# A change to a kernel

A Trainium2 kernel in raw Bass. Each change is traced through the code before it is run; then its result is given, and at the end why.

## The inputs

From the reference program:

~~~python
D_MODEL = 1024
BATCH = 1
SEQ = 512
DEPTH = 2
DEC_BATCH = 1
DEC_SEQ = 32
PAST_LEN = 256
CHUNK = 64
N_META = 16
A_HEADS = 8
A_NOPE = 64
A_ROPE = 32
A_V = 64
A_LORA = 256
ROPE_THETA = 10000.0
B_QHEADS = 8
B_KVHEADS = 2
B_G = B_QHEADS // B_KVHEADS
B_HD = 64
B_WINDOW = 128
B_WCHUNKS = B_WINDOW // CHUNK
C_HEADS = 4
C_DK = 128
C_DV = 256
C_LOWRANK = 16
C_TAU = 16.0
C_BLOCK = 16
D_FF = 4 * D_MODEL
N_BRANCH = 3
Q_BLOCK = 128
EPS = 1e-6
NEG = -1e30
SPLITS = (A_HEADS * A_NOPE, A_HEADS * A_ROPE, A_LORA, A_ROPE,
          B_QHEADS * B_HD, B_KVHEADS * B_HD, B_KVHEADS * B_HD,
          C_HEADS * C_DK, C_HEADS * C_DK, C_HEADS * C_DV, C_LOWRANK, C_HEADS * C_DV,
          N_BRANCH * D_MODEL)
D_IN = sum(SPLITS)
kernel_name = 'hybrid_mla_swa_gla_stream_step'
_drawn_inputs = setup_inputs
def setup_inputs(seed: int = 0) -> dict:
    key = jax.random.key(seed)
    ks = iter(jax.random.split(key, 32))
    def nrm(shape, scale=1.0):
        return scale * jax.random.normal(next(ks), shape, jnp.float32)
    def gain(shape):
        return 1.0 + 0.05 * jax.random.normal(next(ks), shape, jnp.float32)
    win = min(B_WINDOW, PAST_LEN)
    return {
        'x_prompt': nrm((BATCH, SEQ, D_MODEL)),
        'x_sample': nrm((DEC_BATCH, DEC_SEQ, D_MODEL)),
        'cache_A_ckv': nrm((DEPTH, DEC_BATCH, PAST_LEN, A_LORA)),
        'cache_A_krope': nrm((DEPTH, DEC_BATCH, PAST_LEN, A_ROPE)),
        'cache_A_meta_ckv': nrm((DEPTH, DEC_BATCH, N_META, A_LORA)),
        'cache_A_meta_krope': nrm((DEPTH, DEC_BATCH, N_META, A_ROPE)),
        'cache_B_k': nrm((DEPTH, DEC_BATCH, win, B_KVHEADS, B_HD)),
        'cache_B_v': nrm((DEPTH, DEC_BATCH, win, B_KVHEADS, B_HD)),
        'cache_B_meta_k': nrm((DEPTH, DEC_BATCH, N_META, B_KVHEADS, B_HD)),
        'cache_B_meta_v': nrm((DEPTH, DEC_BATCH, N_META, B_KVHEADS, B_HD)),
        'state_C': nrm((DEPTH, DEC_BATCH, C_HEADS, C_DK, C_DV), 0.5),
        'meta_tokens': nrm((N_META, D_MODEL)),
        'g_pre_mix': gain((DEPTH, D_MODEL)),
        'w_in': nrm((DEPTH, D_MODEL, D_IN), D_MODEL ** -0.5),
        'g_kv': gain((DEPTH, A_LORA)),
        'w_uk': nrm((DEPTH, A_LORA, A_HEADS, A_NOPE), A_LORA ** -0.5),
        'w_uv': nrm((DEPTH, A_LORA, A_HEADS, A_V), A_LORA ** -0.5),
        'b_sinks': nrm((DEPTH, B_QHEADS), 0.5),
        'w_alpha': nrm((DEPTH, C_LOWRANK, C_HEADS * C_DK), C_LOWRANK ** -0.5),
        'b_alpha': nrm((DEPTH, C_HEADS * C_DK), 0.1),
        'g_gla': gain((DEPTH, C_DV)),
        'w_up_a': nrm((DEPTH, A_HEADS * A_V, D_MODEL), (A_HEADS * A_V) ** -0.5),
        'w_up_b': nrm((DEPTH, B_QHEADS * B_HD, D_MODEL), (B_QHEADS * B_HD) ** -0.5),
        'w_up_c': nrm((DEPTH, C_HEADS * C_DV, D_MODEL), (C_HEADS * C_DV) ** -0.5),
        'w_out': nrm((DEPTH, D_MODEL, D_MODEL), D_MODEL ** -0.5),
        'g_post_mix': gain((DEPTH, D_MODEL)),
        'g_pre_mlp': gain((DEPTH, D_MODEL)),
        'w_ff1': nrm((DEPTH, D_MODEL, D_FF), D_MODEL ** -0.5),
        'w_ff2': nrm((DEPTH, D_FF, D_MODEL), D_FF ** -0.5),
        'g_post_mlp': gain((DEPTH, D_MODEL)),
    }
def setup_inputs(seed=0):
    import zlib
    import numpy as np
    out = dict(_drawn_inputs(seed))
    spreads = {}
    factors = {'b_sinks': 8.0}
    for name, (base, spread) in spreads.items():
        noise = np.random.default_rng([zlib.crc32(name.encode()), seed]).standard_normal(out[name].shape)
        drawn = base * np.exp(spread * noise) if base else spread * noise
        out[name] = jnp.asarray(drawn.astype(out[name].dtype))
    for name, factor in factors.items():
        out[name] = (out[name] * factor).astype(out[name].dtype)
    return out
~~~

## The kernel

This version passes the check below. Parts that the changes do not touch are left out, as marked.

~~~python
import concourse.bass as bass
from concourse import mybir
from contextlib import ExitStack
import numpy as np
F32 = mybir.dt.float32
F32R = mybir.dt.float32r
ALU = mybir.AluOpType
ACT = mybir.ActivationFunctionType
AX = mybir.AxisListType
P = 128
D = 1024
KD = D // P
SEQ, META, DEC = 512, 16, 32
T = SEQ + META + DEC
HALF = T // 2
DEPTH = 2
CHUNK = 64
PAST = 256
LORA, KL = 256, 2
A_HEADS, A_NOPE, A_ROPE, A_V = 8, 64, 32, 64
B_HEADS, B_KV, B_HD = 8, 2, 64
B_G = B_HEADS // B_KV
WIN = 128
# ... lines 24 to 29 left out
META0, SAMP0 = SEQ, SEQ + META
MIXED = META + DEC
CKEYS = PAST + META
NBLK = T // BLK
K_META, K_FRAME = CKEYS + META + DEC, CKEYS + 2 * META + DEC
KCOLS = K_FRAME + SEQ
# ... lines 36 to 81 left out
        self.count = {e: 0 for e in ("pe", "act", "dve", "pool")}
        self.known = known
        self.seen = {}
    def done(self, engine, name=None):
        self.count[engine] += 1
        if name is not None:
            assert (engine, name) not in self.seen, name
            self.seen[engine, name] = self.count[engine]
        return 1
# ... lines 91 to 94 left out
def build(nc, io, known):
    st = Steps(known)
    ctx = ExitStack()
    with ctx:
# ... lines 99 to 110 left out
        row = 4 * T
# ... lines 112 to 143 left out
        def c_(name, rows=P):
            a, w = CONST[name]
            return const[0:rows, a:a + w]
# ... lines 147 to 151 left out
        def wt(name, shape, dt=F32, off=None):
# ... lines 153 to 157 left out
        kra, _ = wt("kra", [P, T])
        keep = wk["next"]
        state, _ = wt("state", [P, 8, C_DV])
        amat, _ = wt("amat", [P, T])
        ktok, _ = wt("ktok", [P, 6, 128])
        ebl = [wt(f"ebl{i}", [P, T])[0] for i in range(2)]
        cproj = [wt(f"cproj{i}", [P, 6, T])[0] for i in range(2)]
        kend, _ = wt("kend", [P, T])
        bcum = [wt(f"bcum{i}", [P, T])[0] for i in range(2)]
        zlog, _ = wt("zlog", [P, T])
        ztmp, _ = wt("ztmp", [P, T])
        lsig, _ = wt("lsig", [P, T])
        level, _ = wt("level", [P, 2 * SEQ + (SEQ + DEC) + 3 * T + HALF])
# ... lines 171 to 181 left out
        q_cat = at("q_cat", [P, A_HEADS, T], F32, keep)
        oa_raw = at("oa_raw", [P, 4, 2, T], F32, keep)[:, :, 0, :]
        oa_lo = at("oa_lo", [P, 4, 2, T], F32R, keep)[:, :, 0, :]
        oa_hi = at("oa_hi", [P, 4, 2, T], F32R, keep)[:, :, 1, :]
        wk["next"] = keep + 8 * row
        k_cat, k_off = wt("k_cat", [P, A_HEADS, KCOLS])
        qr = at("qr", [P, 2, T], F32, k_off + 6 * 4 * KCOLS)
        qcos = at("qcos", [P, T], F32, k_off + 4 * 4 * KCOLS)
        ckv, _ = wt("ckv", [P, KL, T])
        cct = at("cct", [P, KL, CKEYS], F32, r_x + 4 * row)
        va, _ = wt("va", [P, 4, 512])
        va_48, _ = wt("va_48", [P, 512])
        va_mix, va_cm = va_48[0:MIXED, :], va_48[64:64 + META, :]
        va_c, _ = wt("va_c", [P, 2, 512])
        p_off = wk["next"]
        prob = [wt(f"prob{i}", [P, 1056])[0] for i in range(2)]
# ... lines 198 to 200 left out
        ptf, _ = wt("ptf", [P, 2, 512])
        ptm, _ = wt("ptm", [META, 256])
        stat, _ = wt("stat", [P, 2, 24])
# ... lines 204 to 211 left out
        kb, _ = wt("kb", [P, T])
        vb, _ = wt("vb", [P, T])
        v_own, _ = wt("v_own", [P, 4, 128])
        v_prev, _ = wt("v_prev", [80, 3, 128])
        v_mix, _ = wt("v_mix", [MIXED, 128])
        kb_c, _ = wt("kb_c", [P, WIN + META])
        vb_c, _ = wt("vb_c", [P, 128])
        vb_cm, _ = wt("vb_cm", [META, 128])
        assert wk["next"] <= p_off, (wk["next"], p_off)
        dps = [ctx.enter_context(nc.psum_tensor(f"dense{i}", [P, 512], F32)) for i in range(2)]
        ps = ctx.enter_context(nc.psum_tensor("att", [P, 6, 512], F32))
        S0, S1, M_, T0, T1, O_ = range(6)
        PAIRS = [slice(0, 2), slice(3, 5)]
        pe_done, act_done, dve_done, pool_done = (sem(n) for n in ("pe_done", "act_done", "dve_done", "pool_done"))
# ... lines 226 to 276 left out
        TAIL, TAIL_SELF = {}, 2 * 128 + 4 * (META + DEC) // 2 + DEC // 2
# ... lines 278 to 343 left out
        def layer(l, block):
            H = (slice(0, HALF), slice(HALF, T))
            def A(e, n):
                return st.at(e, n)
# ... lines 348 to 383 left out
            def dense(k=1):
                for _ in range(k):
                    order.append(("dense", next(dn)))
# ... lines 387 to 423 left out
            order.append(("prep_a", "square"))
            dense()
            gla_steps((last, "v out"))
            order.append(("prep_a", 0))
            for steps in ((1, 2), (3, 4, 5), (10, 11), (6, 7), (8, 9, 12, 13)):
                dense()
# ... lines 430 to 440 stand in the diff
            order.append(("prep_b", 1))
            dense(2)
            jobs_b = [("b", kv, i) for kv in range(2) for i in range(5)]
            for j in range(len(jobs_b) + 2):
                order.append(("att", "b", j))
                dense()
# ... lines 447 to 459 left out
            JOBS = {"a": jobs, "b": jobs_b}
# ... lines 461 to 478 left out
            def sig_free(b, n):
                if b == "c":
                    return (dve_done, A("dve", f"evac {UIDX['up_c', n - 2]} 0 1")) if n >= 2 else (dve_done, A("dve", f"gla out {C_HEADS - 1} 1"))
# ... lines 482 to 496 stand in the diff
                sp.dma_start(par[:, :], io["par"][bass.ds(l, 1), :, :].rearrange("a p n -> (a p) n")).then_inc(par_loaded, 16)
                sp.wait_ge(rest_loaded, 16)
                sp.dma_start(w_alpha[96:112, :], io["w_alpha"][bass.ds(l, 1), :, :].rearrange("a p n -> (a p) n")).then_inc(par_loaded, 16)
                def load(slot, u):
                    sp.dma_start(wraw[slot][:, :], io["w"][bass.ds(l * NU + u, 1), :, :].rearrange("a p n -> (a p) n")
                                 ).then_inc(w_loaded[slot], 16)
                for u in range(WSLOTS, NU):
                    sp.wait_ge(pe_done, A("pe", f"dense {u - WSLOTS}"))
# ... lines 505 to 508 left out
                for n, slot in enumerate(AHEAD):
                    sp.wait_ge(pe_done, A("pe", f"dense {NU - WSLOTS + n}"))
# ... lines 511 to 516 left out
            def _(pe):
                first_use = set()
                def dense_unit(u):
                    kind, n = UNITS[u]
                    nout, kt = outs_of(kind)
# ... lines 522 to 579 left out
                def gla(h, s):
# ... lines 581 to 592 left out
                    if s == "p lev 0":
# ... lines 594 to 596 left out
                        for i, pair in enumerate(PAIR):
                            pe.wait_ge(dve_done, A("dve", f"gla lev {h} {i}"))
                            for n_, m in enumerate(pair):
                                e = level_of(m)
                                rows = 64 if m == 64 else P
                                for sb in range(4):
                                    c0 = 256 * n_ + 64 * sb
                                    late = halves_of(m, e[:, 128 * sb:128 * sb + 128])[1]
                                    mm = pe.matmul(ps[0:rows, PAIR_BANK[i], c0:c0 + 64].rearrange("p (g t) -> p g t", t=m),
                                                   e[:, 128 * sb:128 * sb + rows], late, start=(n_ == 0 and sb == 0), stop=True,
                                                   skip_group_check=True)
                            mm.then_inc(pe_done, st.done("pe", f"gla lev {h} {i}"))
                    if s == "p lev 1":
# ... lines 610 to 629 left out
                        for a, n in ((META0, META), (SAMP0, DEC)):
                            c0 = TAIL_SELF + a - META0
                            mm = pe.matmul(ps[0:n, O_, c0:c0 + n], kk[:, a:a + n], q[:, a:a + n], start=False, stop=True,
                                           skip_group_check=True)
# ... lines 634 to 666 left out
                    if s == "p o":
                        pe.wait_ge(dve_done, A("dve", f"gla state {h}"))
                        for vt in range(2):
                            for sb in range(6):
                                a, n = SUPER[sb]
                                if n == 128:
                                    dst = ps[:, (M_, O_)[vt], a:a + n]
                                else:
                                    dst = ps[:, T1, 48 * vt + a - SEQ:48 * vt + a - SEQ + n]
# ... lines 676 to 738 left out
                def scores(br, j):
                    _, t, i = JOBS[br][j]
                    if br == "a":
                        if j >= 1:
                            pe.wait_ge(dve_done, A("dve", f"a shift {j - 1}"))
                        if j == 0:
                            pe.wait_ge(k_spread, 16 * A_HEADS)
                            for e, name in PREP_A_OVER:
                                pe.wait_ge({"act": act_done, "dve": dve_done, "pool": pool_done}[e], A(e, name))
                        for a in range(2):
# ... lines 749 to 762 stand in the diff
                        else:
                            pe.wait_ge(act_done, A("act", "b vtok"))
                            pe.wait_ge(dve_done, A("dve", "b vtok"))
                            pe.wait_ge(dve_done, A("dve", f"evac {UIDX['qb', 3]} 0 1"))
                            pe.wait_ge(b_loaded, 48)
                        r64 = slice(64 * t, 64 * t + 64)
                        for g in range(B_G):
                            if i < 4:
                                c0 = 208 * (g % 2)
                                qc = slice(128 * i, 128 * i + 128)
                                parts = [(0, 192, kb[r64, 128 * i - 64:128 * i + 128])] if i > 0 else [(64, 128, kb[r64, qc])]
                                parts.append((192, META, kb[r64, META0:SAMP0]))
                                rows = P
                            else:
                                c0 = 192 * (g % 2)
                                qc = slice(META0, T)
                                parts = [(0, WIN + META, kb_c[r64, :]), (WIN + META, MIXED, kb[r64, META0:T])]
                                rows = MIXED
                            for n_, (o, w, key) in enumerate(parts):
                                mm = pe.matmul(ps[0:rows, S0 + g // 2, c0 + o:c0 + o + w], qb[r64, g, qc], key,
                                               start=(g % 2 == 0 and n_ == 0), stop=True, skip_group_check=True)
                    mm.then_inc(pe_done, st.done("pe", f"{br} scores {j}"))
                def turn(br, j):
                    _, t, i = JOBS[br][j]
                    pe.wait_ge(pool_done, A("pool", f"{br} prob {j}"))
                    if j >= 1:
# ... lines 789 to 807 stand in the diff
                                o = 0 if i > 0 else -64
                                c = slice(128 * g, 128 * g + 128)
                                if i > 0:
                                    pe.transpose(ps[0:64, T1, c], pb[:, g, 0:64], c_("ident"))
                                pe.transpose(ps[:, T0, c], pb[:, g, 64 + o:192 + o], c_("ident"))
                                mm = pe.matmul(ps[64:80, T1, c], pb[:, g, 192 + o:208 + o], c_("ident"), start=True, stop=True,
                                               skip_group_check=True)
                            else:
                                idn = const[0:MIXED, 0:MIXED]
                                c = slice(48 * g, 48 * g + 48)
                                pe.transpose(ps[:, T0, c], pb[0:MIXED, g, 0:WIN], idn)
                                pe.transpose(ps[0:MIXED, T1, c], pb[0:MIXED, g, 144:192], idn)
                                mm = pe.transpose(ps[0:META, M_, c], pb[0:MIXED, g, 128:144], idn)
                    mm.then_inc(pe_done, st.done("pe", f"{br} turn {j}"))
                def values(br, j):
                    _, t, i = JOBS[br][j]
                    pe.wait_ge(dve_done, A("dve", f"{br} turned {j}"))
# ... lines 825 to 843 stand in the diff
                            dst = ps[64 * t:64 * t + 64, O_, 0:512]
                            pe.matmul(dst, v_own[:, i, hc], ptf[:, 0, :], start=True, stop=False)
                            r = slice(0 if i > 0 else 64, 80)
                            mm = pe.matmul(dst, v_prev[r, max(i - 1, 0), hc], ptf[r, 1, :], start=False, stop=True)
                        else:
                            dst = ps[64 * t:64 * t + 64, O_, 0:192]
# ... lines 850 to 853 left out
                def prep_b(s):
                    if s == 0:
                        pe.wait_ge(act_done, A("act", f"evac {UIDX['vb', 0]} 0 1"))
                        pe.wait_ge(dve_done, A("dve", f"a o {len(jobs) - 1}"))
# ... lines 858 to 861 left out
                        for i in range(3):
                            pe.matmul(ps[64:80, T1, 128 * i:128 * i + 128], vb[:, META0:SAMP0], c_("ident"), start=True, stop=True,
                                      skip_group_check=True)
# ... lines 865 to 889 left out
            def _(act):
# ... lines 891 to 894 left out
                count = {"stored": 0}
# ... lines 896 to 902 left out
                def round_tile(dst, src, wait, name):
                    act.wait_ge(*wait)
                    act.activation(dst, src, ACT.Copy).then_inc(act_done, st.done("act", name))
                def link(ins, name=None):
                    ins.then_inc(act_done, st.done("act", name))
                    act.wait_ge(act_done, st.count["act"])
# ... lines 909 to 970 left out
                def square(u, hf, src):
# ... lines 972 to 974 left out
                    dst = sqsum if n == 0 else sqpart[n % 2]
# ... lines 976 to 1092 left out
                def prep_a(s):
# ... lines 1094 to 1130 left out
                    if s not in ("square", "load", 0) and prep_evac(s) == "act":
# ... lines 1132 to 1149 left out
                        else:
                            for i, (_, _, n, dst) in enumerate(VA_TILES[s - 10]):
                                act.activation(dst, ps[0:n, pair.start + i, :], ACT.Copy).then_inc(
                                    act_done, st.done("act", f"prep a {s}" if i == len(VA_TILES[s - 10]) - 1 else None))
                def att(br, j):
# ... lines 1155 to 1174 stand in the diff
                for step in order:
                    if step[0] == "dense":
                        evac(step[1])
                        after_evac(step[1])
# ... lines 1179 to 1190 left out
                    elif step[0] == "prep_b":
                        if step[1] == 0:
                            act.wait_ge(pe_done, A("pe", f"a values {len(jobs) - 1}"))
                            for dst, name in ((kb_c, "b_k"), (vb_c, "b_v"), (vb_cm, "b_vm")):
                                act.dma_start(dst[:, :], io[name][bass.ds(l, 1)].rearrange("a p n -> (a p) n")).then_inc(b_loaded, 16)
# ... lines 1196 to 1220 left out
            def _(dve):
                def link(ins, name=None):
                    ins.then_inc(dve_done, st.done("dve", name))
                    dve.wait_ge(dve_done, st.count["dve"])
# ... lines 1225 to 1232 left out
                def evac(u, outs=None):
# ... lines 1234 to 1243 left out
                    for o in (range(outs_of(kind)[0]) if outs is None else outs):
                        for hf in range(2):
# ... lines 1246 to 1248 left out
                            if kind.startswith("gate"):
                                dve.wait_ge(act_done, A("act", f"gate ln {u} {hf}"))
                                s = sig[:, n % 2, c]
                                ins = dve.scalar_tensor_tensor(s, src, 0.0, s, ALU.min, ALU.subtract)
# ... lines 1253 to 1278 left out
                            elif kind == "up_c":
# ... lines 1280 to 1282 left out
                                ins = dve.tensor_tensor(y[:, n, c], sig[:, n % 2, c], src, ALU.mult)
                            elif kind in ("up_a", "up_b"):
                                dve.wait_ge(act_done, A("act", f"sig {UIDX['gate_' + kind[-1], n + o]} {hf}"))
                                ins = dve.tensor_tensor(sig[:, o, c], sig[:, o, c], src, ALU.mult)
                            elif kind == "ff2":
# ... lines 1288 to 1292 left out
                                else:
                                    if hf == 0:
                                        dve.wait_ge(dve_done, A("dve", f"evac {UIDX['ff2', n - 8]} 0 1"))
                                    ins = dve.tensor_tensor(facc[:, m, c], facc[:, m, c], src, ALU.add)
# ... lines 1297 to 1338 left out
                def gla(h, s):
# ... lines 1340 to 1349 left out
                    if s.startswith("v lev"):
# ... lines 1351 to 1355 left out
                        for m in PAIR[i]:
                            for (e0, e1), (t0, t1) in spans_of(m):
# ... lines 1358 to 1361 left out
                                ins = dve.tensor_tensor(e_late, e_late, q_late, ALU.mult)
# ... lines 1363 to 1377 left out
                    if s.startswith("v amat"):
# ... lines 1379 to 1404 left out
                        else:
# ... lines 1406 to 1410 left out
                            for a, n in ((META0, META), (SAMP0, DEC)):
                                c0 = TAIL_SELF + a - META0
# ... lines 1413 to 1455 left out
                def prep_a(s):
# ... lines 1457 to 1482 left out
                    if s >= 4 and prep_evac(s) == "dve":
                        pair = prep_pair(s)
                        dve.wait_ge(pe_done, A("pe", f"prep a {s}"))
                        if s < 8:
                            if s == 7:
                                dve.wait_ge(act_done, A("act", "qraw 1"))
                            for a, r in ((0, slice(0, 64)), (1, slice(64, 128))):
# ... lines 1490 to 1492 left out
                                dve.tensor_copy(k_cat[0:64, h, CKEYS:K_META], ps[r, pair.start + 1, 256:256 + MIXED]).then_inc(dve_done, st.done("dve"))
                                dve.tensor_copy(k_cat[0:64, h, K_META:K_FRAME], ps[r, pair.start + 1, 256:256 + META]
                                                ).then_inc(dve_done, st.done("dve", f"prep a {s}" if a == 1 else None))
                        elif s < 10:
                            for a, r in ((0, slice(0, 64)), (1, slice(64, 128))):
                                h = 4 * (s - 8) + a
                                dve.tensor_copy(k_cat[0:64, h:h + 3:2, 0:CKEYS], ps[r, pair, 0:CKEYS]
                                                ).then_inc(dve_done, st.done("dve", f"prep a {s}" if a == 1 else None))
                        else:
                            for i, (_, _, n, dst) in enumerate(VA_TILES[s - 10]):
                                dve.tensor_copy(dst, ps[0:n, pair.start + i, :]).then_inc(dve_done, st.done("dve", f"prep a {s}" if i == len(VA_TILES[s - 10]) - 1 else None))
                def att(br, j, up):
# ... lines 1505 to 1511 stand in the diff
                        sm = stat[0:rows, j % 2, :]
                        dve.wait_ge(pe_done, A("pe", f"{br} scores {j}"))
                        if j >= 2:
                            dve.wait_ge(pe_done, A("pe", f"{br} turn {j - 2}"))
                            dve.wait_ge(pool_done, A("pool", f"{br} prob {j - 2}"))
                        elif br == "b":
                            dve.wait_ge(pe_done, A("pe", f"a turn {len(jobs) - 1}"))
                        if br == "a" and i < 4:
                            nf = 128 * (i + 1)
                            c0 = nf if i == 3 else META + nf
                            link(dve.memset(ps[0:CHUNK, S0:S1 + 1, c0 - CHUNK:c0], NEG))
                        if br == "a" and i < 3:
# ... lines 1524 to 1530 stand in the diff
                            dve.tensor_reduce(sm[:, 0:2], ps[:, S0:S1 + 1, 0:nf], AX.X, ALU.max).then_inc(dve_done, st.done("dve"))
                            link(dve.tensor_reduce(sm[:, 2:4], mt, AX.X, ALU.max))
                            link(dve.tensor_tensor(sm[:, 4:6], sm[:, 0:2], sm[:, 2:4], ALU.max))
# ... lines 1534 to 1548 stand in the diff
                                    dist = c_("dist")[:, 208 - nk:208]
                                else:
                                    src = ps[0:rows, S0 + g // 2, 192 * (g % 2):192 * (g % 2) + 192]
                                    dist = c_("dist_s", rows)
                                slope = 2.0 ** -(4 * t + g + 1)
                                dve.scalar_tensor_tensor(pb[0:rows, g, 0:nk], dist, -slope / B_SCALE, src, ALU.mult, ALU.add
                                                         ).then_inc(dve_done, st.done("dve", f"b bias {j}" if g == 3 else None))
                            link(dve.tensor_scalar(pb[0:rows, :, nk], p_("sinks", 4 * t, 4, rows), 1.0 / B_SCALE, None, ALU.mult))
# ... lines 1557 to 1563 stand in the diff
                        jj = j - 1
                        _, t, i = JOBS[br][jj]
                        if jj >= 1:
# ... lines 1567 to 1580 stand in the diff
                            dve.tensor_copy(ptf[r, 1, :], ps[r, T1, :]).then_inc(dve_done, st.done("dve", f"b turned {jj}"))
                        else:
                            dve.tensor_copy(ptf[:, 0, 0:192], ps[:, T0, 0:192]).then_inc(dve_done, st.done("dve"))
                            dve.tensor_copy(ptf[0:MIXED, 1, 0:192], ps[0:MIXED, T1, 0:192]).then_inc(dve_done, st.done("dve"))
                            dve.tensor_copy(ptm[:, 0:192], ps[0:META, M_, 0:192]).then_inc(dve_done, st.done("dve", f"b turned {jj}"))
                    if j >= 2:
                        jj = j - 2
                        _, t, i = JOBS[br][jj]
                        dve.wait_ge(pe_done, A("pe", f"{br} values {jj}"))
# ... lines 1590 to 1595 stand in the diff
                            dve.tensor_copy(ob_raw[r, :, qc], ps[r, O_, 0:4 * w].rearrange("p (g n) -> p g n", g=4)
# ... lines 1597 to 1605 stand in the diff
                        evac(step[1], [1] if early else None)
                    elif step[0] == "norm":
                        norm(step[1])
                    elif step[0] == "tokens":
# ... lines 1610 to 1614 left out
                    elif step[0] == "prep_b":
                        if step[1] == 1:
                            dve.wait_ge(pe_done, A("pe", "b vtok"))
                            dve.tensor_copy(v_prev[:, :, :].rearrange("p a n -> p (a n)"), ps[0:80, T1, 0:384]).then_inc(dve_done, st.done("dve"))
                            dve.tensor_copy(v_mix[:, :], ps[0:MIXED, M_, 0:128]).then_inc(dve_done, st.done("dve", "b vtok"))
# ... lines 1620 to 1623 left out
                    elif step[0] == "split_y":
                        for k in Y_SPLIT[step[1]]:
                            if lo_engine("y", k) == "dve":
                                dve.wait_ge(act_done, A("act", f"y hi {k}"))
# ... lines 1628 to 1630 left out
            def _(pool):
                def link(ins, name=None):
                    ins.then_inc(pool_done, st.done("pool", name))
                    pool.wait_ge(pool_done, st.count["pool"])
# ... lines 1635 to 1667 left out
                def gla(h, s):
# ... lines 1669 to 1673 left out
                    if s.startswith("v arg"):
# ... lines 1675 to 1678 left out
                        for m in PAIR[i]:
                            for (e0, e1), (t0, t1) in spans_of(m):
# ... lines 1681 to 1683 left out
                                pool.tensor_tensor(e_first, ref, b_first, ALU.subtract).then_inc(pool_done, st.done("pool"))
                                ins = pool.tensor_tensor(e_late, b_late, ref, ALU.subtract)
                                done = m == PAIR[i][1] and t1 in (SEQ if m == 32 else T,)
                                ins.then_inc(pool_done, st.done("pool", f"gla arg {h} {i}" if done else None))
                    if s == "v end":
                        if h > 0:
                            pool.wait_ge(pe_done, A("pe", f"gla ktok {h - 1} 1"))
                        for a, w, b in ((0, 128, 4), (META0, META, 1), (SAMP0, DEC, 1)):
                            src = bc[:, a:a + w * b].rearrange("p (b t) -> p b t", b=b)
                            pool.tensor_tensor(kend[:, a:a + w * b].rearrange("p (b t) -> p b t", b=b),
                                               src[:, :, w - 1:w].to_broadcast([P, b, w]), src, ALU.subtract
                                               ).then_inc(pool_done, st.done("pool", f"gla kend {h}" if a == SAMP0 else None))
                def att(br, j):
# ... lines 1697 to 1711 stand in the diff
                        lo_tile(ob_lo[:, :, BLOCKS[i]], ob_raw[:, :, BLOCKS[i]], ob_hi[:, :, BLOCKS[i]], f"ob lo {i}", f"ob hi {i}")
                for step in order:
                    if step[0] == "dense":
                        evac(step[1])
# ... lines 1716 to 1746 left out
def shape_constants():
    c = np.zeros((P, NCONST), np.float32)
    def put(name, value, rows=P):
# ... lines 1750 to 1778 left out
    seen = (k // CHUNK <= q // CHUNK) & (k // CHUNK > q // CHUNK - WIN // CHUNK)
# ... lines 1780 to 1812 left out
        elif kind in ("up_a", "up_b"):
# ... lines 1814 to 1843 left out
    two = range(DEPTH)
# ... lines 1845 to 1870 left out
    _, known = program(None)
    nc, _ = program(known)
# ... lines 1873 to 1883 left out
~~~

## The check

Each version is built for the chip and then run in the instruction-level simulator with its race detector on. The run must end, and the outputs must be finite and agree with the reference within bounds. A version can fail by a data race, a semaphore race, a deadlock, NaN or inf, wrong values, a read of memory that it has not written, or a refusal by the build. The simulator fills memory that was never written with NaN and refuses most reads of bytes that still belong to an earlier tile. The race detector takes semaphore waits and drains, with what follows from them, as order. Queue order serves between TensorE's matmuls and transposes, except in the row-tile case below; on another engine it does not order a compute instruction's write after an earlier compute instruction's read, whatever the distance. It also counts as data races, when nothing orders them, two engines on one PSUM bank and 32-partition quadrant, reads included; two matmuls from different row tiles of one tiling mode into one bank and quadrant; and two Pool instructions in which different Q7 cores both read or both write the same 16 partitions, the cores being counted from each operand's start partition. A wait on an engine's compute instruction covers its earlier compute instructions. Most reads of SBUF or PSUM bytes last written under another tensor's name are refused, padding included.

## Change 1, to the kernel above

~~~diff
--- before.py
+++ after.py
@@ -430,11 +430,10 @@
                 if steps[0] == 1:
                     gla_steps((last, "v oc"))
                 order += [("prep_a", s) for s in steps]
-            jobs = [("a", t, i) for t in range(4) for i in range(5)]
+            jobs = [("a", t, i) for t in range(4) for i in range(4)]
             for j in range(len(jobs) + 2):
                 order.append(("att", "a", j))
-                if j not in (5, 10, 15, 21):
-                    dense()
+                dense()
             dense(2)
             order.append(("prep_b", 0))
             dense(2)
@@ -482,15 +481,17 @@
                 if b == "a" and n < 2:
                     return dve_done, A("dve", f"evac {UIDX['up_c', n + 6]} 0 1")
                 return pool_done, A("pool", f"y a {n + 6}" if n < 2 else f"y {b} {n - 2}")
+            def tiles_of(br, i):
+                return (0, 4) if br == "a" and i == 0 else (i,)
             def key_count(br, i):
                 if br == "a":
                     return 128 * (i + 1) + META if i < 4 else 320
                 return (144 if i == 0 else 208) if i < 4 else 192
-            def prob_view(br, j):
-                _, t, i = JOBS[br][j]
+            def prob_view(br, j, i):
                 nk = key_count(br, i)
                 if br == "a":
-                    return prob[j % 2][:, 0:2 * nk].rearrange("p (a n) -> p a n", a=2)
+                    c0 = 2 * key_count("a", 0) if i == 4 else 0
+                    return prob[j % 2][:, c0:c0 + 2 * nk].rearrange("p (a n) -> p a n", a=2)
                 return prob[j % 2][:, 0:4 * (nk + 1)].rearrange("p (a n) -> p a n", a=4)
             @block.sync
             def _(sp):
@@ -749,14 +750,16 @@
                             h = 2 * t + a
                             if i < 3:
                                 mm = pe.matmul(ps[:, S0 + a, 0:META + 128 * (i + 1)], q_cat[:, h, 128 * i:128 * i + 128],
-                                               k_cat[:, h, K_META:K_FRAME + 128 * (i + 1)], start=True, stop=True)
-                            elif i == 3:
+                                               k_cat[:, h, K_META:K_FRAME + 128 * (i + 1)], start=True, stop=True, skip_group_check=True)
+                            else:
+                                if j >= 3:
+                                    pe.wait_ge(dve_done, A("dve", f"a o {j - 3}"))
                                 pe.matmul(ps[:, S0 + a, 0:SEQ], q_cat[:, h, 384:SEQ], k_cat[:, h, K_FRAME:KCOLS], start=True, stop=True)
                                 mm = pe.matmul(ps[:, M_, META * a:META * a + META], q_cat[:, h, 384:SEQ], k_cat[:, h, K_META:K_FRAME],
                                                start=(a == 0), stop=True, skip_group_check=True)
-                            else:
-                                mm = pe.matmul(ps[0:MIXED, S0 + a, 0:K_META], q_cat[:, h, META0:T], k_cat[:, h, 0:K_META],
-                                               start=True, stop=True)
+                            if i == 0:
+                                mm = pe.matmul(ps[0:MIXED, S0 + a, 144:144 + K_META], q_cat[:, h, META0:T], k_cat[:, h, 0:K_META],
+                                               start=False, stop=True, skip_group_check=True)
                     else:
                         if j >= 1:
                             pe.wait_ge(dve_done, A("dve", f"b bias {j - 1}"))
@@ -789,19 +792,19 @@
                         pe.wait_ge(dve_done, A("dve", f"{br} turned {j - 1}"))
                     if j >= 2:
                         pe.wait_ge(dve_done, A("dve", f"{br} o {j - 2}"))
-                    pb = prob_view(br, j)
+                    pb = prob_view(br, j, i)
                     if br == "a":
                         for a in range(2):
-                            if i < 4:
-                                for kt in range(i + 1):
-                                    pe.transpose(ps[:, T0 + a, 128 * kt:128 * kt + 128], pb[:, a, META + 128 * kt:META + 128 * kt + 128],
-                                                 c_("ident"))
-                                mm = pe.transpose(ps[0:META, O_, 256 + 128 * a:384 + 128 * a],
-                                                  pb[:, a, 0:META], c_("ident"))
-                            else:
+                            for kt in range(i + 1):
+                                pe.transpose(ps[:, T0 + a, 128 * kt:128 * kt + 128], pb[:, a, META + 128 * kt:META + 128 * kt + 128],
+                                             c_("ident"))
+                            mm = pe.transpose(ps[0:META, O_, 256 + 128 * a:384 + 128 * a],
+                                              pb[:, a, 0:META], c_("ident"))
+                            if i == 0:
+                                pm = prob_view(br, j, 4)
                                 idn = const[0:MIXED, 0:MIXED]
                                 for n_, (c0, w) in enumerate(((0, 128), (128, 128), (CKEYS, MIXED), (PAST, META))):
-                                    mm = pe.transpose(ps[0:w, T0 + a, 48 * n_:48 * n_ + 48], pb[0:MIXED, a, c0:c0 + w], idn)
+                                    mm = pe.transpose(ps[0:w, T0 + a, 128 + 48 * n_:176 + 48 * n_], pm[0:MIXED, a, c0:c0 + w], idn)
                     else:
                         for g in range(B_G):
                             if i < 4:
@@ -825,19 +828,20 @@
                     if j >= 1:
                         pe.wait_ge(dve_done, A("dve", f"{br} o {j - 1}"))
                     if br == "a":
-                        w = 128 if i < 4 else MIXED
-                        if i < 4:
-                            parts = [(va[:, kt, :], lambda a, kt=kt: ptf[:, a, 128 * kt:128 * kt + 128]) for kt in range(i + 1)]
-                            parts.append((va_mix[0:META, :], lambda a: ptm[:, 128 * a:128 * a + 128]))
-                        else:
-                            parts = [(va_c[:, 0, :], lambda a: ptf[:, a, 0:48]), (va_c[:, 1, :], lambda a: ptf[:, a, 48:96]),
-                                     (va_mix[:, :], lambda a: ptf[0:MIXED, a, 96:144]),
-                                     (va_cm[:, :], lambda a: ptf[64:64 + META, a, 144:192])]
-                        for n_, (v, pt) in enumerate(parts):
-                            for a in range(2):
-                                hc = slice(64 * (2 * t + a), 64 * (2 * t + a) + 64)
-                                mm = pe.matmul(ps[64 * a:64 * a + 64, O_, 0:w], v[:, hc], pt(a),
-                                               start=(n_ == 0), stop=(n_ == len(parts) - 1))
+                        for tile in tiles_of(br, i):
+                            dst = ps[:, O_, 0:128] if tile < 4 else ps[:, M_, 0:MIXED]
+                            if tile < 4:
+                                parts = [(va[:, kt, :], lambda a, kt=kt: ptf[:, a, 128 * kt:128 * kt + 128]) for kt in range(i + 1)]
+                                parts.append((va_mix[0:META, :], lambda a: ptm[:, 128 * a:128 * a + 128]))
+                            else:
+                                parts = [(va_c[:, 0, :], lambda a: ptf[:, a, 128:176]), (va_c[:, 1, :], lambda a: ptf[:, a, 176:224]),
+                                         (va_mix[:, :], lambda a: ptf[0:MIXED, a, 224:272]),
+                                         (va_cm[:, :], lambda a: ptf[64:64 + META, a, 272:320])]
+                            for n_, (v, pt) in enumerate(parts):
+                                for a in range(2):
+                                    hc = slice(64 * (2 * t + a), 64 * (2 * t + a) + 64)
+                                    mm = pe.matmul(dst[64 * a:64 * a + 64, :], v[:, hc], pt(a),
+                                                   start=(n_ == 0), stop=(n_ == len(parts) - 1), skip_group_check=True)
                     else:
                         hc = slice(64 * t, 64 * t + 64)
                         if i < 4:
@@ -1155,20 +1159,21 @@
                     n = len(JOBS[br])
                     if j < n:
                         _, t, i = JOBS[br][j]
-                        pb = prob_view(br, j)
-                        nk = key_count(br, i)
-                        rows = P if i < 4 else MIXED
-                        act.wait_ge(dve_done, A("dve", f"{br} shift {j}"))
                         k = 2 if br == "a" else 4
-                        w = nk if br == "a" else nk + 1
                         sc = A_SCALE if br == "a" else B_SCALE
-                        for a in range(k):
-                            act.activation(pb[0:rows, a, 0:w], pb[0:rows, a, 0:w], ACT.Exp, scale=sc,
-                                           accum_out=stat[0:rows, j % 2, 8 + a:9 + a]
-                                           ).then_inc(act_done, st.done("act", f"{br} exp {j}" if a == k - 1 else None))
-                    if br == "a" and j >= 6 and (j - 6) % 5 == 0:
-                        t = (j - 6) // 5
-                        round_tile(oa_hi[:, t, :], oa_raw[:, t, :], (dve_done, A("dve", f"a o {5 * t + 4}")), f"oa hi {t}")
+                        for tile in tiles_of(br, i):
+                            act.wait_ge(dve_done, A("dve", f"{br} shift {j} {tile}"))
+                            pb = prob_view(br, j, tile)
+                            w = pb.shape[2]
+                            rows = P if tile < 4 else MIXED
+                            s0 = 10 if br == "a" and tile == 4 else 8
+                            for a in range(k):
+                                act.activation(pb[0:rows, a, 0:w], pb[0:rows, a, 0:w], ACT.Exp, scale=sc,
+                                               accum_out=stat[0:rows, j % 2, s0 + a:s0 + a + 1]
+                                               ).then_inc(act_done, st.done("act", f"{br} exp {j} {tile}" if a == k - 1 else None))
+                    if br == "a" and j >= 5 and (j - 5) % 4 == 0:
+                        t = (j - 5) // 4
+                        round_tile(oa_hi[:, t, :], oa_raw[:, t, :], (dve_done, A("dve", f"a o {4 * t + 3}")), f"oa hi {t}")
                     if br == "b" and j >= 7:
                         i = j - 7
                         round_tile(ob_hi[:, :, BLOCKS[i]], ob_raw[:, :, BLOCKS[i]], (dve_done, A("dve", f"b o {j - 2}")), f"ob hi {i}")
@@ -1505,7 +1510,7 @@
                     n = len(JOBS[br])
                     if j < n:
                         _, t, i = JOBS[br][j]
-                        pb = prob_view(br, j)
+                        pb = prob_view(br, j, i)
                         nk = key_count(br, i)
                         k = 2 if br == "a" else 4
                         rows = P if i < 4 else MIXED
@@ -1524,7 +1529,9 @@
                             link(dve.tensor_reduce(sm[:, 4:6], ps[:, S0:S1 + 1, 0:nk], AX.X, ALU.max))
                             mx = sm[:, 4:6].rearrange("p (a n) -> p a n", n=1)
                             dve.tensor_tensor(pb[:, :, :], ps[:, S0:S1 + 1, 0:nk], mx.to_broadcast([P, 2, nk]), ALU.subtract
-                                              ).then_inc(dve_done, st.done("dve", f"a shift {j}"))
+                                              ).then_inc(dve_done, st.done("dve", f"a shift {j} {i}"))
+                            if i > 0:
+                                st.seen["dve", f"a shift {j}"] = st.count["dve"]
                         elif br == "a" and i == 3:
                             nf = nk - META
                             mt = ps[0:rows, M_, 0:32].rearrange("p (a n) -> p a n", a=2)
@@ -1534,15 +1541,19 @@
                             mx = sm[:, 4:6].rearrange("p (a n) -> p a n", n=1)
                             dve.tensor_tensor(pb[:, :, META:nk], ps[:, S0:S1 + 1, 0:nf], mx.to_broadcast([P, 2, nf]), ALU.subtract).then_inc(dve_done, st.done("dve"))
                             dve.tensor_tensor(pb[:, :, 0:META], mt, mx.to_broadcast([P, 2, META]), ALU.subtract
-                                              ).then_inc(dve_done, st.done("dve", f"a shift {j}"))
-                        elif br == "a":
+                                              ).then_inc(dve_done, st.done("dve", f"a shift {j} {i}"))
+                            st.seen["dve", f"a shift {j}"] = st.count["dve"]
+                        if br == "a" and i == 0:
+                            pb = prob_view(br, j, 4)
+                            rows = MIXED
+                            sm = stat[0:rows, j % 2, :]
                             ms = c_("mask_s", MIXED).rearrange("p (a n) -> p a n", a=1).to_broadcast([MIXED, 2, 320])
-                            link(dve.tensor_tensor(pb[0:rows, :, :], ps[0:rows, S0:S1 + 1, 0:320], ms, ALU.add))
-                            link(dve.tensor_reduce(sm[:, 4:6], pb[0:rows, :, :], AX.X, ALU.max))
-                            mx = sm[:, 4:6].rearrange("p (a n) -> p a n", n=1)
+                            link(dve.tensor_tensor(pb[0:rows, :, :], ps[0:rows, S0:S1 + 1, 144:464], ms, ALU.add), f"a shift {j}")
+                            link(dve.tensor_reduce(sm[:, 6:8], pb[0:rows, :, :], AX.X, ALU.max))
+                            mx = sm[:, 6:8].rearrange("p (a n) -> p a n", n=1)
                             dve.tensor_tensor(pb[0:rows, :, :], pb[0:rows, :, :], mx.to_broadcast([rows, 2, 320]), ALU.subtract
-                                              ).then_inc(dve_done, st.done("dve", f"a shift {j}"))
-                        else:
+                                              ).then_inc(dve_done, st.done("dve", f"a shift {j} 4"))
+                        elif br == "b":
                             for g in range(4):
                                 if i < 4:
                                     src = ps[:, S0 + g // 2, 208 * (g % 2) + 208 - nk:208 * (g % 2) + 208]
@@ -1557,7 +1568,7 @@
                             link(dve.tensor_reduce(sm[:, 4:8], pb[0:rows, :, :], AX.X, ALU.max))
                             mx = sm[:, 4:8].rearrange("p (a n) -> p a n", n=1)
                             dve.tensor_tensor(pb[0:rows, :, :], pb[0:rows, :, :], mx.to_broadcast([rows, 4, nk + 1]), ALU.subtract
-                                              ).then_inc(dve_done, st.done("dve", f"b shift {j}"))
+                                              ).then_inc(dve_done, st.done("dve", f"b shift {j} {i}"))
                     if up is not None:
                         evac(up, [0])
                     if 1 <= j <= n:
@@ -1567,14 +1578,12 @@
                             dve.wait_ge(pe_done, A("pe", f"{br} values {jj - 1}"))
                         dve.wait_ge(pe_done, A("pe", f"{br} turn {jj}"))
                         if br == "a":
-                            if i < 4:
-                                nf = 128 * (i + 1)
-                                dve.tensor_copy(ptf[:, :, 0:nf], ps[:, T0:T1 + 1, 0:nf]).then_inc(dve_done, st.done("dve"))
-                                dve.tensor_copy(ptm[:, 0:256], ps[0:META, O_, 256:512]).then_inc(dve_done, st.done("dve", f"a turned {jj}"))
-                            else:
-                                dve.tensor_copy(ptf[:, :, 0:96], ps[:, T0:T1 + 1, 0:96]).then_inc(dve_done, st.done("dve"))
-                                dve.tensor_copy(ptf[0:MIXED, :, 96:144], ps[0:MIXED, T0:T1 + 1, 96:144]).then_inc(dve_done, st.done("dve"))
-                                dve.tensor_copy(ptf[64:64 + META, :, 144:192], ps[0:META, T0:T1 + 1, 144:192]).then_inc(dve_done, st.done("dve", f"a turned {jj}"))
+                            nf = 224 if i == 0 else 128 * (i + 1)
+                            dve.tensor_copy(ptf[:, :, 0:nf], ps[:, T0:T1 + 1, 0:nf]).then_inc(dve_done, st.done("dve"))
+                            if i == 0:
+                                dve.tensor_copy(ptf[0:MIXED, :, 224:272], ps[0:MIXED, T0:T1 + 1, 224:272]).then_inc(dve_done, st.done("dve"))
+                                dve.tensor_copy(ptf[64:64 + META, :, 272:320], ps[0:META, T0:T1 + 1, 272:320]).then_inc(dve_done, st.done("dve"))
+                            dve.tensor_copy(ptm[:, 0:256], ps[0:META, O_, 256:512]).then_inc(dve_done, st.done("dve", f"a turned {jj}"))
                         elif i < 4:
                             dve.tensor_copy(ptf[:, 0, :], ps[:, T0, :]).then_inc(dve_done, st.done("dve"))
                             r = slice(0 if i > 0 else 64, 80)
@@ -1590,6 +1599,8 @@
                         qc = slice(128 * i, 128 * i + 128) if i < 4 else slice(META0, T)
                         w = 128 if i < 4 else MIXED
                         if br == "a":
+                            if i == 0:
+                                dve.tensor_copy(oa_raw[:, t, META0:T], ps[:, M_, 0:MIXED]).then_inc(dve_done, st.done("dve"))
                             dve.tensor_copy(oa_raw[:, t, qc], ps[:, O_, 0:w]).then_inc(dve_done, st.done("dve", f"a o {jj}"))
                         else:
                             r = slice(64 * t, 64 * t + 64)
@@ -1597,9 +1608,13 @@
                                             ).then_inc(dve_done, st.done("dve", f"b o {jj}"))
                     if j < n:
                         k = 2 if br == "a" else 4
-                        sm = stat[0:P if JOBS[br][j][2] < 4 else MIXED, j % 2, :]
-                        dve.wait_ge(act_done, A("act", f"{br} exp {j}"))
-                        dve.reciprocal(sm[:, 12:12 + k], sm[:, 8:8 + k]).then_inc(dve_done, st.done("dve", f"{br} rsum {j}"))
+                        i = JOBS[br][j][2]
+                        for tile in tiles_of(br, i):
+                            s0 = 2 if br == "a" and tile == 4 else 0
+                            sm = stat[0:P if tile < 4 else MIXED, j % 2, :]
+                            dve.wait_ge(act_done, A("act", f"{br} exp {j} {tile}"))
+                            dve.reciprocal(sm[:, 12 + s0:12 + s0 + k], sm[:, 8 + s0:8 + s0 + k]
+                                           ).then_inc(dve_done, st.done("dve", f"{br} rsum {j} {tile}"))
                 for at_step, step in enumerate(order):
                     if step[0] == "dense":
                         early = order[at_step - 1][0] == "att" and UNITS[step[1]][0] in ("up_a", "up_b")
@@ -1697,15 +1712,18 @@
                     n = len(JOBS[br])
                     if j < n:
                         _, t, i = JOBS[br][j]
-                        pb = prob_view(br, j)
                         k = 2 if br == "a" else 4
-                        rows = P if i < 4 else MIXED
-                        w = pb.shape[2]
-                        pool.wait_ge(dve_done, A("dve", f"{br} rsum {j}"))
-                        rs = stat[0:rows, j % 2, 12:12 + k].rearrange("p (a n) -> p a n", n=1).to_broadcast([rows, k, w])
-                        pool.tensor_tensor(pb[0:rows, :, :], pb[0:rows, :, :], rs, ALU.mult).then_inc(pool_done, st.done("pool", f"{br} prob {j}"))
-                    if br == "a" and j >= 6 and (j - 6) % 5 == 0:
-                        t = (j - 6) // 5
+                        for tile in tiles_of(br, i):
+                            pool.wait_ge(dve_done, A("dve", f"{br} rsum {j} {tile}"))
+                            pb = prob_view(br, j, tile)
+                            w = pb.shape[2]
+                            rows = P if tile < 4 else MIXED
+                            s0 = 14 if br == "a" and tile == 4 else 12
+                            rs = stat[0:rows, j % 2, s0:s0 + k].rearrange("p (a n) -> p a n", n=1).to_broadcast([rows, k, w])
+                            pool.tensor_tensor(pb[0:rows, :, :], pb[0:rows, :, :], rs, ALU.mult
+                                               ).then_inc(pool_done, st.done("pool", f"{br} prob {j}" if tile == tiles_of(br, i)[-1] else None))
+                    if br == "a" and j >= 5 and (j - 5) % 4 == 0:
+                        t = (j - 5) // 4
                         lo_tile(oa_lo[:, t, :], oa_raw[:, t, :], oa_hi[:, t, :], f"oa lo {t}", f"oa hi {t}")
                     if br == "b" and j >= 7:
                         i = j - 7
~~~

### Trace

1. The hunks in order.
   - Job list: `range(5)` becomes `range(4)`, so 16 "a" jobs instead of 20, with a dense unit after every att step.
   - `tiles_of` is new. `prob_view` takes a tile, and tile 4 starts at column 288 of `prob`.
   - `scores`: tile 4 rides with i = 0 in banks S0/S1, columns 144:464. i = 3 waits on `a o j-3` before writing M_.
   - `turn`: tile 4 transposes go to T0/T1 columns 128:320.
   - `values`: tile 4 goes to M_ columns 0:48, read from `ptf` 128:320.
   - ACT: exp per tile, sums in stat 8:10 and 10:12; the `oa hi` schedule moves to `(j - 5) % 4`.
   - DVE: shift names per tile, stat 6:8 for the second max, one `ptf` copy set, an `oa_raw` copy from M_, reciprocals per tile.
   - Pool: multiply per tile; `oa lo` schedule likewise.

2. Job and dense counts. Before: 22 att steps less four gives 18 dense units. Now: 18 att steps give 18. Units after the phase keep their index. The last "a" dense used to follow att 20, ahead of `oa hi 3` at att 21, and now follows att 17, after every `oa hi`, so a dense unit cannot have come before its `oa` input through this. Parity of the job count stays even. `len(jobs) - 1` is used in the later waits, so those follow the list.

3. Sizes. CKEYS = 272, K_META = 320. Score columns 144 + 320 = 464, within 512. Prob columns 288 + 640 = 928, within 1056. T columns 128 + 4·48 = 320. The highest stat column is 15 of 24. No buffer grows.

4. PSUM bits in scores, i = 0. Does `start=False` accumulate on old data? For each a the first matmul is `start=True` over 128 partitions of bank S0 + a. By the Trainium skill's PSUM page this clears the bits of the whole 2 KiB bank in the quadrants it writes, here all four. It then sets columns 0:144 only. The tail matmul into 144:464 finds clear bits and overwrites. The next job in the bank (i = 1) opens with `start=True` again. Both operands have all 128 partitions, so there is one row tile. Closed.

5. NEG memset at i = 0: nf = 128, c0 = 144, so columns 80:144 are written, short of the tail at 144. It is linked before the reads. Closed.

6. When may scores 1 overwrite S0/S1? It waits `a shift 0`. For i = 0 that name sits on the mask add, the last PSUM read: `link(dve.tensor_tensor(... ps[0:rows, S0:S1 + 1, 144:464], ms, ALU.add), f"a shift {j}")`. The tile 0 subtract is earlier on DVE and is covered. For i > 0 `st.seen[...] = st.count["dve"]` gives the alias directly after the last shift. For t = 1, job 4 behaves alike. Closed.

7. DVE tile 4 chain: mask add linked, reduce into stat 6:8 linked, in-place subtract last. Each read follows a wait. ACT may already run exp on tile 0 and write stat 8:10; the DVE columns 4:6 and 6:8 are disjoint from these. Tile 0's view 0:288 and tile 4's 288:928 are disjoint. For "b", the branch is now `elif br == "b"`, reached because the i = 0 test asks for br "a"; i = 1..3 of "a" match neither branch. Closed.

8. Prob slot reuse. At j = 2, DVE waits on `a turn 0` and `a prob 0`; the latter name is placed on the last tile of `tiles_of`, tile 4, which covers tile 0. Job 0 now touches prob0 columns 288:928 earlier than before. These bytes overlay the GLA area. DVE writes them only after scores 0, behind PE's GLA work and the `PREP_A_OVER` waits. That list itself is left out, so its exact content cannot be read.

9. Do the new early reads of `k_cat[:, h, 0:K_META]` and `q_cat[:, h, META0:T]` have producers in time? Previously job 4 read them; now job 0 does. In `order`, prep steps 8 and 9 precede every att, and scores 0 waits on `k_spread` 16·8 and `PREP_A_OVER` before the loop over a. The old i = 4 branch had no wait of its own, only `a shift 3`. That chain could have supplied ACT order through exp, so membership of the list matters. Nothing printed shows a missing member; this stays the residual doubt.

10. exp, reciprocal, multiply. Job 0: exp 0 0 waits shift 0 0; exp 0 4 waits shift 0 4. DVE waits each exp before its reciprocal, writing 12:14 and 14:16. Pool waits `rsum 0 0`, then `rsum 0 4`. DVE issues both shifts before waiting on either exp, so there is no cycle. Both Pool instructions start at partition 0, so each Q7 core keeps its own partitions. Stat reuse at j + 2 waits on `prob j`. For "b" job 0 the wait on `a turn 15` implies `a prob 15`, and Pool's earlier ones. Closed.

11. turn and turned. Turn 0 writes T0/T1 columns 0:128 on 128 rows, 128:224 on 128 rows, 224:272 on 48 rows, 272:320 on 16 rows. DVE copies 0:224 on all rows, 224:272 on 48, and 272:320 from 16 rows to partitions 64:80. `values` reads exactly these, and `ptm` 0:256. The name `a turned` is on the last copy. The `ptf` rewrite waits on `values jj-1`. Every byte read is written under its own name. Closed.

12. M_ by hand. Values 0 (PE step 2) writes M_ 0:48; DVE att 2 waits `a values 0`, copies M_ then O_, and names the latter `a o 0`. Scores 3 (step 3) waits `a o 0`, then writes M_ 0:32. DVE att 3 reads it. Values 4 (step 6) waits `a turned 4`, issued in att 5 after shift 3. Scores 7 waits `a o 4`. Last: values 12, `a o 12`, scores 15; prep_b waits `a o 15`. So no two engines meet in M_. Step 3's wait needs only att 2 and values 0, so no cycle.

13. Row tiles in M_: parts with K = 128, 128, 48 at partition 0 and 16 at partition 64. The K = 16 product of tile 0 at partition 0 goes to O_, a different bank. Within M_ only one K = 16 product per half occurs, and K = 48 has a different tile height. Halves a = 0 and 1 occupy different quadrants, so each `start=True` clears only its own. Closed.

14. Overlay of `oa_raw` on `q_cat`: both start at `keep`, and `oa_raw[:, t]` is head 2t while `oa_hi[:, t]` is head 2t + 1. `a o 4t` writes columns 0:128 and 512:560 of head 2t, both read only by scores 4t, finished before values 4t. Scores 4t+3 still reads 384:512, which is untouched until `a o 4t+3`. At j = 4t + 5, `oa_hi` waits `a o 4t+3`, so all scores of that t have ended; j = 17 gives t = 3. ACT puts exp 5 ahead of that round, and DVE att 5 issues shift 5 before and needs exp 5 only after `a o 3`. No cycle.

15. Legality: new PSUM operands belong to PE and DVE only; Pool and ACT exp stay in SBUF. Slicing `dst` and `pb.shape[2]` use forms already present. Renamed events (`shift`, `exp`, `rsum`) have all printed users updated; left-out lines cannot be checked.

16. Forecast. No printed line yields a fault. The riskiest new access is tile 4's output in M_ against the i = 3 meta scores, closed by `pe.wait_ge(dve_done, A("dve", f"a o {j - 3}"))`. The doubt left is the earlier first use of cache keys, resting on the `PREP_A_OVER` waits. A pass is expected.

Verdict before the run: it passes the check (chance of passing: 83 in 100).

### Result

The version passed the check. It also gave the right result on a Trainium2 chip.

## Why change 1 passed

A near version failed with a data race:

~~~text
PsumBankConflict: PSUM bank conflict (core 0): PE WRITE(att) and the earlier PE WRITE(att) both use PSUM bank 7, partitions 0-31, and nothing orders them: the earlier instruction is PE instruction #2151 and engine PE is only synchronized with PE instructions through #2088. PSUM collision: two Tensor Engine matmuls from different row tiles (stationary operands at SBUF partitions 64 and 0, tiling mode 32x64) write the same PSUM bank quadrant (partitions 0-63 and 0-63) without ordering. The PE array runs different row tiles of one tiling mode concurrently; on trn2 this is NRT error 1004 (PSUM_COLLISION) at 4 or more fp32 columns per matmul and silently wrong sums at 1-2 columns.
[cut]
~~~

From that version to this one:

~~~diff
--- before.py
+++ after.py
@@ -753,4 +753,6 @@
                                                k_cat[:, h, K_META:K_FRAME + 128 * (i + 1)], start=True, stop=True, skip_group_check=True)
                             else:
+                                if j >= 3:
+                                    pe.wait_ge(dve_done, A("dve", f"a o {j - 3}"))
                                 pe.matmul(ps[:, S0 + a, 0:SEQ], q_cat[:, h, 384:SEQ], k_cat[:, h, K_FRAME:KCOLS], start=True, stop=True)
                                 mm = pe.matmul(ps[:, M_, META * a:META * a + META], q_cat[:, h, 384:SEQ], k_cat[:, h, K_META:K_FRAME],
@@ -827,6 +829,6 @@
                         pe.wait_ge(dve_done, A("dve", f"{br} o {j - 1}"))
                     if br == "a":
-                        for tile in tiles_of(br, i)[::-1]:
-                            c = slice(0, 128) if tile < 4 else slice(128, 128 + MIXED)
+                        for tile in tiles_of(br, i):
+                            dst = ps[:, O_, 0:128] if tile < 4 else ps[:, M_, 0:MIXED]
                             if tile < 4:
                                 parts = [(va[:, kt, :], lambda a, kt=kt: ptf[:, a, 128 * kt:128 * kt + 128]) for kt in range(i + 1)]
@@ -839,5 +841,5 @@
                                 for a in range(2):
                                     hc = slice(64 * (2 * t + a), 64 * (2 * t + a) + 64)
-                                    mm = pe.matmul(ps[64 * a:64 * a + 64, O_, c], v[:, hc], pt(a),
+                                    mm = pe.matmul(dst[64 * a:64 * a + 64, :], v[:, hc], pt(a),
                                                    start=(n_ == 0), stop=(n_ == len(parts) - 1), skip_group_check=True)
                     else:
@@ -1599,5 +1601,5 @@
                         if br == "a":
                             if i == 0:
-                                dve.tensor_copy(oa_raw[:, t, META0:T], ps[:, O_, 128:128 + MIXED]).then_inc(dve_done, st.done("dve"))
+                                dve.tensor_copy(oa_raw[:, t, META0:T], ps[:, M_, 0:MIXED]).then_inc(dve_done, st.done("dve"))
                             dve.tensor_copy(oa_raw[:, t, qc], ps[:, O_, 0:w]).then_inc(dve_done, st.done("dve", f"a o {jj}"))
                         else:
~~~

The easiest break is two K = 16 products from different row tiles in one bank. In job i = 0, tile 0 ends on `va_mix[0:META, :]` (SBUF partition 0) and tile 4 on `va_cm[:, :]` (`va_48[64:64 + META, :]`, partition 64).

The near version wrote both to O_, at columns 0:128 and 128:176, tile 4 first. Its message names stationary operands at partitions 64 and 0, mode 32x64, bank 7, partitions 0-63. Two dense banks plus O_ = 5 give bank 7, so the pair is likely these two products for a = 0. Disjoint columns do not help. The rule is in the message and on the Trainium skill's PSUM page: different row tiles of one tiling mode may not write one bank and quadrant unordered.

Here `dst = ps[:, O_, 0:128] if tile < 4 else ps[:, M_, 0:MIXED]` separates the banks, and `dst[64 * a:64 * a + 64, :]` carries it to the matmul. In the kernel before the change, the tiles were separate jobs, with the wait on `{br} o {j - 1}` between them.

M_ also holds the i = 3 meta scores, so the new wait on `a o {j - 3}` keeps PE from overwriting tile 4's result before DVE copies it: scores 3 waits for `a o 0`. Removing only that wait: not run.

The trace in hindsight. Step 13 decided it: it put the partition-64 and partition-0 K = 16 products in different banks, exactly what the near version lacked. Step 12 closed the reuse of M_ that this move creates; recounted, 3 - 3 = 0, 7 - 3 = 4, 11 - 3 = 8 (which the step leaves out) and 15 - 3 = 12 are the tile 4 jobs. Step 16 ranked the M_ reuse as riskiest, while the near run shows the row-tile conflict; both were closed. Step 9 left the earlier first read of `k_cat` and `q_cat` on the left-out `PREP_A_OVER`, step 8 the `prob` overlay likewise; the pass settles both for the simulator's check. Step 12's PE step numbers rest on the left-out PE loop.

To carry over. When two attention tiles are merged into one job, list each product's stationary start partition, tiling mode and output bank; if two row tiles of one mode fall in one bank and quadrant, disjoint columns do not separate them, and a bank chosen instead needs its other users ordered too.
